# A change to a kernel

A Trainium2 kernel in raw Bass. Each change is traced through the code before it is run; then its result is given, and at the end why.

## The inputs

From the reference program:

~~~python
D_MODEL = 1024
BATCH = 1
SEQ = 512
DEPTH = 1
DEC_BATCH = 8
DEC_SEQ = 8
PAST_LEN = 1024
PAGE_SIZE = 128
N_ATT_HEADS = 16
ATT_HEAD_DIM = 64
N_KV_HEADS = 4
GQA = N_ATT_HEADS // N_KV_HEADS
ATT_WIDTH = N_ATT_HEADS * ATT_HEAD_DIM
KV_WIDTH = 2 * N_KV_HEADS * ATT_HEAD_DIM
BLK = 64
N_SEL = 16
WINDOW = 512
N_BRANCH = 3
Q_BLOCK = 128
N_BUCKETS = 32
MAX_DISTANCE = 128
SSD_HEADS = 16
SSD_HEAD_DIM = 64
SSD_INNER = SSD_HEADS * SSD_HEAD_DIM
SSD_GROUPS = 2
SSD_STATE = 128
CONV_W = 4
CONV_DIM = SSD_INNER + 2 * SSD_GROUPS * SSD_STATE
CHUNK = 128
D_MIX = ATT_WIDTH + SSD_INNER
D_FF = 2816
IN_SPLITS = (ATT_WIDTH, KV_WIDTH, KV_WIDTH, KV_WIDTH, N_BRANCH * N_ATT_HEADS, SSD_INNER, CONV_DIM, SSD_HEADS)
D_IN = ATT_WIDTH + 3 * KV_WIDTH + N_BRANCH * N_ATT_HEADS + SSD_INNER + CONV_DIM + SSD_HEADS
EPS = 1e-6
kernel_name = 'hymba_nsa_ssd_macaron_step'
~~~

The reference program's inputs, by name, type and shape:

~~~text
x_prompt: float32 [1, 512, 1024]
x_sample: float32 [8, 8, 1024]
cache_cmp_kv: float32 [1, 80, 128, 4, 2, 64]
cache_slc_kv: float32 [1, 80, 128, 4, 2, 64]
cache_win_kv: float32 [1, 8, 512, 4, 2, 64]
state_ssm: float32 [1, 8, 16, 64, 128]
state_conv: float32 [1, 8, 3, 1536]
page_table: int32 [8, 8]
rel_table: float32 [32, 16]
ffn1_pre: float32 [1, 1024]
ffn1_post: float32 [1, 1024]
ffn1_w_in: float32 [1, 1024, 5632]
ffn1_w_out: float32 [1, 2816, 1024]
mix_pre: float32 [1, 1024]
mix_post: float32 [1, 1024]
w_in: float32 [1, 1024, 5184]
w_out: float32 [1, 2048, 1024]
att_out_norm: float32 [1, 1024]
cmp_pe: float32 [1, 64, 2, 64]
w_cmp: float32 [1, 64, 2, 64, 64]
conv_w: float32 [1, 4, 1536]
conv_b: float32 [1, 1536]
dt_bias: float32 [1, 16]
a_log: float32 [1, 16]
d_skip: float32 [1, 16]
ssd_norm: float32 [1, 1024]
ffn2_pre: float32 [1, 1024]
ffn2_post: float32 [1, 1024]
ffn2_w_in: float32 [1, 1024, 5632]
ffn2_w_out: float32 [1, 2816, 1024]
~~~

## The kernel

This version passes the check below. Parts that the changes do not touch are left out, as marked.

~~~python
from contextlib import ExitStack
import numpy as np
import concourse.bass as bass
from concourse import mybir
F32 = mybir.dt.float32
I32 = mybir.dt.int32
F32R = mybir.dt.float32r
ALU = mybir.AluOpType
ACT = mybir.ActivationFunctionType
AXX = mybir.AxisListType.X
D_MODEL, SEQ, DEC_BATCH, DEC_SEQ, PAST_LEN, PAGE = 1024, 512, 8, 8, 1024, 128
N_HEADS, HD, N_KV, GQA = 16, 64, 4, 4
ATT_WIDTH, KV_WIDTH = 1024, 512
BLK, WINDOW, N_BUCKETS, MAX_DISTANCE = 64, 512, 32, 128
# ... lines 15 to 20 left out
P = 128
NS = DEC_BATCH * DEC_SEQ
T = SEQ + NS
TILES = [(i * P, P) for i in range(SEQ // P)] + [(SEQ, NS)]
# ... lines 25 to 27 left out
PAGES = PAST_LEN // PAGE
ALL_PAGES = DEC_BATCH * PAGES
# ... lines 30 to 32 left out
XP = XP_S + DEC_BATCH * XP_RUN
# ... lines 34 to 54 left out
def constants():
# ... lines 56 to 66 left out
    block = (2 * (order % PAGES) + order // PAGES).astype(np.float32)
# ... lines 68 to 71 left out
    rows[:NS, 2, :DEC_BATCH] = np.arange(NS)[:, None] // DEC_SEQ == np.arange(DEC_BATCH)[None, :]
    return {"c_hot": hot, "c_squares": squares, "c_rows": rows}
IDENT, TRI, ONES, BTRI, BONES, GROUP = range(6)
def turns(eng, first, count):
    yield 0
    with eng.Fori(1, count if first else count - 1) as i:
        yield i
    if not first:
        yield count - 1
def known(i):
    return isinstance(i, int)
# ... lines 83 to 97 left out
def build(nc, io, out):
    with ExitStack() as ctx:
# ... lines 100 to 120 left out
        kc_all = sb("kc_all", [P, 2, 2, ALL_PAGES])
# ... lines 122 to 127 left out
        arena = sb("arena", [P, AW])
# ... lines 129 to 131 left out
        PS = ctx.enter_context(nc.psum_tensor("PS", [P, 8, 512], F32))
        def at(o, *dims):
            n = int(np.prod(dims))
            assert o + n <= AW, (o, n)
            v = arena[:, o:o + n]
            if len(dims) == 1:
                return v
            names = "abcd"[:len(dims)]
            return v.rearrange("p (" + " ".join(names) + ") -> p " + " ".join(names),
                               **{c: d for c, d in zip(names[1:], dims[1:])})
        ident = sq6[:, IDENT, :]
        scr_r = nc.dram_tensor("scr_r", (N_HEADS, LEN_R), F32)
        scr_o = nc.dram_tensor("scr_o", (N_BRANCH, NS, ATT_WIDTH), F32)
# ... lines 145 to 150 left out
        def setup():
# ... lines 152 to 165 left out
            def load_pages(eng, first, count):
                with eng.Fori(0, count) as j:
                    page = eng.value_load(page_sb[0:1, bass.ds(j + first, 1)], min_val=0, max_val=N_POOL - 1)
                    eng.dma_start(pg[:, bass.ds((j + first) * 512, 512)],
                                  cache[bass.ds(page, 1), :, :].rearrange("a p n -> (a p) n")).then_inc(ld_p, 16)
# ... lines 171 to 179 left out
            with nc.Block() as block:
                @block.sync
                def _(sp):
# ... lines 183 to 190 left out
                    sp.dma_start(xnat[0:NS, 4, :], io["x_sample"].rearrange("b t d -> (b t) d")).then_inc(ld, 16)
# ... lines 192 to 196 left out
                    for half in range(2):
                        for odd in range(2):
                            sp.dma_start(kc_all[64 * odd:64 * odd + 64, :, half, :],
# ... lines 200 to 207 left out
                def _(act):
                    with nc.allow_non_contiguous_dma(reason="rows of 256 bytes; small vectors spread over partitions"):
# ... lines 210 to 222 left out
                        for k, name in enumerate(["dt_bias", "a_log"]):
                            h = io[name]
                            act.dma_start(small[:, k, :], bass.AP(h.tensor, 0, [[0, P], [1, SSD_HEADS]])).then_inc(s_small, 16)
                        for half in range(2):
                            act.dma_start(small[half * 64:half * 64 + 64, 3, 0:8],
                                          bass.AP(io["d_skip"].tensor, half, [[0, 64], [2, 8]])).then_inc(s_small, 16)
# ... lines 229 to 249 left out
                def _(pe):
# ... lines 251 to 282 left out
                    for q in range(4):
                        pe.wait_ge(ld_w[q % 2], 32 * (q // 2 + 1))
                        for j in range(QD):
                            c, d = (QD * q + j) // 64, (QD * q + j) % 64
                            rhs = bass.AP(pg.tensor, pg.offset + c * 64 + d, [pg.ap[0], [P, NCOL]])
# ... lines 288 to 347 left out
        class Norm:
            def __init__(self, tag, src):
                self.src = src
                self.sq, self.acc, self.tot, self.root, self.r = (sem(tag + n) for n in ("_sq", "_acc", "_tot", "_root", "_rstd"))
            def square(self, act, k):
                if k >= 3:
                    act.wait_ge(self.acc, k - 2)
                act.activation(sqr[:, k % 2, :] if k else sacc[:, :], self.src[:, k, :], ACT.Square,
# ... lines 356 to 373 left out
        def project_out(tag, w, kc, x, y, o_round, o_raw, gain, source=None, beside=None):
# ... lines 375 to 381 left out
            with nc.Block() as block:
                @block.sync
                def _(sp):
                    for m in turns(sp, True, KD):
                        for s in range(2):
                            if not known(m):
                                sp.wait_ge(s_l[s], m)
                            sp.dma_start(raw[s], wv[:, s * kp:(s + 1) * kp, bass.ds(m * P, P)]).then_inc(land[s], 16)
# ... lines 390 to 392 left out
                def _(pe):
                    for i in turns(pe, True, KD // 2):
                        for c in range(2):
                            m = 2 * i + c
                            for s in range(2):
                                pe.wait_ge(s_l[s], m + 1)
                                if s == 0 and not (known(m) and m < 2):
                                    pe.wait_ge(ev, m - 1)
                                for k in range(kp):
                                    if source is not None and known(m) and m == 0:
# ... lines 403 to 407 left out
                def _(act):
                    def round_piece(s, m):
                        act.wait_ge(land[s], (m + 1) * 16)
                        if not (known(m) and m == 0):
                            act.wait_ge(mm[s], m)
                        act.copy(ws[s].h, raw[s]).then_inc(s_h[s], 1)
                    for s in range(2):
                        round_piece(s, 0)
                    if source is not None:
                        for k in range(kc):
                            act.copy(x.h[:, k, :], source[:, k, :]).then_inc(s_src_h, 1)
# ... lines 419 to 454 left out
        def copies(sp, m):
            sp.dma_start(scr_t.ap()[bass.ds(2 * m, 2), :, :], scr_r.ap()[bass.ds(2 * m, 2), FIRST_T:FIRST_T + LEN_T].unsqueeze(1)
                         .to_broadcast([2, P, LEN_T])).then_inc(s_tables, 16)
            sp.dma_start(out["s_win_kv"][0, bass.ds(m, 1), 0:WINDOW - DEC_SEQ].rearrange("b t h c d -> b t (h c d)"),
                         io["cache_win_kv"][0, bass.ds(m, 1), DEC_SEQ:WINDOW].rearrange("b t h c d -> b t (h c d)")).then_inc(s_out, 16)
        def ffn(tag, w_in, w_out, pre, post, beside=None):
# ... lines 461 to 473 left out
            with nc.Block() as block:
                @block.sync
                def _(sp):
                    for c in turns(sp, True, KF):
                        for side in range(2):
                            if not known(c):
                                sp.wait_ge(s_l[side], c)
                            sp.dma_start(raw[side], wv[:, :, bass.ds(c * P + side * D_FF, P)]).then_inc(land[side], 16)
                @block.tensor
                def _(pe):
                    nrm.total(pe)
                    for i in turns(pe, True, KF // 2):
                        for j in range(2):
                            c = 2 * i + j
                            for side in range(2):
                                pe.wait_ge(s_l[side], c + 1)
                                if side == 0 and not (known(c) and c < 2):
                                    pe.wait_ge(s_prod, c - 1)
                                for k in range(KD):
                                    if known(c) and c == 0 and side == 0:
# ... lines 494 to 497 left out
                def _(act):
                    def round_piece(side, c):
                        act.wait_ge(land[side], (c + 1) * 16)
                        if not (known(c) and c == 0):
                            act.wait_ge(mm[side], c)
                        act.copy(ws[side].h, raw[side]).then_inc(s_h[side], 1)
# ... lines 504 to 508 left out
                    for k in range(KD):
                        act.wait_ge(s_x, k + 1)
                        act.copy(x.h[:, k, :], xt[k % 3]).then_inc(s_xh, 1)
                    for i in turns(act, False, KF // 2):
                        for j in range(2):
                            c = 2 * i + j
                            last = known(c) and c == KF - 1
# ... lines 516 to 522 left out
                            act.copy(h.h[:, bass.ds(c, 1), :].rearrange("p a n -> p (a n)"), tmp[j]).then_inc(s_hh, 1)
                @block.vector
                def _(dve):
# ... lines 526 to 544 left out
                    for i in turns(dve, False, KF // 2):
                        for j in range(2):
                            c = 2 * i + j
                            last = known(c) and c == KF - 1
# ... lines 549 to 552 left out
                            if not known(c) or c >= 2:
# ... lines 554 to 558 left out
                            row = bass.ds(c, 1)
# ... lines 560 to 564 left out
        O_OT = 0
        O_Q = O_OT + 16 * T
        O_NAT = O_Q + 8 * T
# ... lines 568 to 575 left out
        def mixer_in():
# ... lines 577 to 581 left out
            def load_q(sp, pair, g):
                for e in range(2):
                    sp.dma_start(raw[pair][:, :, 64 * e:64 * e + 64],
                                 w_in[:, :, bass.ds((8 * pair + 4 * e + g) * 64, 64)]).then_inc(land_q[pair], 16)
# ... lines 586 to 590 left out
            with nc.Block() as block:
                @block.sync
                def _(sp):
# ... lines 594 to 604 left out
                    for br in range(3):
# ... lines 606 to 608 left out
                        if br < 2:
                            sdst = [out["s_cmp_kv"], out["s_slc_kv"]][br]
                            sp.dma_start(sdst.rearrange("a b t h c d -> (a b t) (h c d)"), nat[0:NS, br, 4, :]).then_inc(s_out, 16)
                        else:
                            for b in range(DEC_BATCH):
                                sp.dma_start(out["s_win_kv"][0, b, WINDOW - DEC_SEQ:WINDOW].rearrange("t h c d -> t (h c d)"),
                                               nat[b * 8:b * 8 + 8, 2, 4, :]).then_inc(s_out, 16)
                    outs[0] += 3 + 2 + 8 + DEC_BATCH
# ... lines 617 to 638 left out
                def _(act):
# ... lines 640 to 642 left out
                    for k in range(KD):
                        act.wait_ge(s_xn, k + 1)
                        act.copy(xh.h[:, k, :], xn[:, k, :]).then_inc(s_h, 1)
                    u = 0
                    for br in range(3):
                        for i, (t0, n) in enumerate(TILES):
                            act.wait_ge(mm, u + 1)
                            act.copy(nat[0:n, br, i, :], PS[0:n, u % 4, :]).then_inc(ev, 1)
                            u += 1
                @block.vector
                def _(dve):
# ... lines 654 to 664 left out
                    dve.tensor_copy(gdt[0:NS, 4, :], PS[0:NS, 6, 256:320]).then_inc(s_ev2, 1)
# ... lines 666 to 671 left out
            with nc.Block() as block:
                @block.sync
                def _(sp):
                    with nc.allow_non_contiguous_dma(reason="rows of 256 bytes"):
                        with sp.Fori(1, GQA) as g:
# ... lines 677 to 679 left out
                    with sp.Fori(0, NC) as i:
                        for s in range(2):
                            sp.wait_ge(s_l[s], i + GQA)
                            sp.dma_start(raw[s], w_in[:, :, bass.ds(COL_Z + (2 * i + s) * P, P)]).then_inc(land[s], 16)
                @block.tensor
                def _(pe):
                    def chunk(s, n):
                        pe.wait_ge(s_l[s], n + 1)
                        if not (known(n) and n == 0):
# ... lines 689 to 692 left out
                    for g in turns(pe, True, GQA):
# ... lines 694 to 699 left out
                    with pe.Fori(0, NC) as i:
# ... lines 701 to 703 left out
                def _(act):
                    act.dma_start(stn, io["state_conv"].rearrange("a b w n -> (a b w) n")).then_inc(s_in, 16)
                    def round_piece(s, n, land_sem, value):
                        act.wait_ge(land_sem, value)
                        if not (known(n) and n == 0):
                            act.wait_ge(mm[s], n)
                        act.copy(ws[s].h, raw[s]).then_inc(s_h[s], 1)
                    for g in turns(act, True, GQA):
                        for s in range(2):
                            round_piece(s, g, land_q[s], (g + 1) * 32)
                    with act.Fori(0, NC) as i:
# ... lines 715 to 717 left out
                def _(dve):
# ... lines 719 to 724 left out
                    with dve.Fori(0, GQA) as g:
                        for s in range(2):
                            rest_of_piece(s, g + 1)
                            dve.wait_ge(mm[s], g + 1)
                            row = qT[:, bass.ds(4 * s + g, 1), :].rearrange("p a n -> p (a n)")
# ... lines 730 to 735 left out
                    with dve.Fori(0, 4) as i:
                        for s in range(2):
                            rest_of_piece(s, i + (GQA + 1))
                            dve.wait_ge(mm[s], i + (GQA + 1))
                            row = zT[:, bass.ds(2 * i + s, 1), :].rearrange("p a n -> p (a n)")
                            dve.tensor_copy(cut(row), both(2 * s)).then_inc(ev[s], 1)
                    def xbc(i, s):
                        dve.wait_ge(mm[s], i + (GQA + 5))
                        row = xp[:, bass.ds(2 * i + s, 1), :].rearrange("p a n -> p (a n)")
# ... lines 745 to 749 left out
                    with dve.Fori(0, 5) as i:
# ... lines 751 to 755 left out
        def finish_out():
            ynat = at(0, 5, D_MODEL)
            mm, ev = sem("fo_mm"), sem("fo_ev")
            with nc.Block() as block:
# ... lines 760 to 779 left out
                def _(sp):
                    for i in range(5):
# ... lines 782 to 784 left out
                        else:
                            sp.dma_start(out["y_sample"].rearrange("b t d -> (b t) d"), ynat[0:NS, 4, :]).then_inc(s_out, 16)
# ... lines 787 to 847 left out
        def ssd():
# ... lines 849 to 873 left out
            with nc.Block() as block:
                @block.sync
                def _(sp):
                    for b in range(DEC_BATCH):
# ... lines 878 to 883 left out
                    sp.wait_ge(S["hn"], DEC_BATCH)
                    sp.dma_start(s_states[DEC_BATCH - 1], h0[(DEC_BATCH - 1) % 3]).then_inc(s_ho[(DEC_BATCH - 1) % 3], 16)
                    for s in range(3):
                        sp.wait_ge(s_ho[s], 16 * ((DEC_BATCH + 2 - s) // 3))
# ... lines 888 to 892 left out
                def _(pe):
# ... lines 894 to 960 left out
                    n = NS
                    pe.wait_ge(S["cbm"], NC)
                    for b in range(DEC_BATCH):
# ... lines 964 to 989 left out
                def _(act):
# ... lines 991 to 1004 left out
                    for b in range(DEC_BATCH):
# ... lines 1006 to 1008 left out
                        for g in range(2):
                            act.copy(h0t[:, 4 * g:4 * g + 4, :].rearrange("p a b -> p (a b)"), PS[:, 4 + g, :]).then_inc(S["h0c"], 1)
                @block.vector
                def _(dve):
# ... lines 1013 to 1033 left out
                    for c, (t0, n) in enumerate(TILES):
# ... lines 1035 to 1074 left out
                        if sample:
                            for b in range(DEC_BATCH):
# ... lines 1077 to 1088 left out
                            dve.wait_ge(S["yoff"], NC - 1 + DEC_BATCH)
# ... lines 1090 to 1115 left out
                    dve.wait_ge(s_ho[0], 16 * ((DEC_BATCH + 2) // 3))
                    for g in range(2):
                        dve.tensor_copy(h0[0][:, 4 * g:4 * g + 4, :].rearrange("p a b -> p (a b)"), PS[:, 4 + g, :]).then_inc(S["psc"], 1)
        def ssd_gate_norm():
            s_g, s_sq, s_use, s_root, s_r, s_f = (sem("sn_" + n) for n in ("g", "sq", "use", "root", "r", "f"))
            gs = [at(O_XP, T), at(O_XP + T, T)]
            with nc.Block() as block:
# ... lines 1123 to 1134 left out
                def _(act):
# ... lines 1136 to 1141 left out
                    for g in range(2):
                        act.wait_ge(s_use, 4 * g + 4)
                        act.activation(gs[g][:, 0:SEQ], PS[:, 2 * g, :], ACT.Sqrt, bias=eps_sb[:, 0:1]).then_inc(s_root, 1)
                        act.activation(gs[g][:, SEQ:T], PS[:, 2 * g + 1, 0:NS], ACT.Sqrt, bias=eps_sb[:, 0:1]).then_inc(s_root, 1)
                @block.tensor
                def _(pe):
                    for k in range(8):
# ... lines 1149 to 1151 left out
                        pe.matmul(PS[:, 2 * g + 1, 0:NS], sq6[:, ONES, :], sqr[:, k % 2, SEQ:T], start=(k % 4 == 0),
                                  stop=(k % 4 == 3)).then_inc(s_use, 1)
        O_ON = O_Z
        O_SG = O_ON + 5 * ATT_WIDTH
        O_KTN = O_SG + 5 * 48
        O_FREE = O_KTN + 256
        onat, sg, ktn = at(O_ON, 5, ATT_WIDTH), at(O_SG, 5, 48), at(O_KTN, 2, 2, NS)
        def kt_transposes(pe, bank, rows, row0=0):
            for h in range(N_KV):
                c0 = h * P - (HD if h % 2 else 0)
                m = pe.transpose(PS[:, bank, h * P:h * P + rows.shape[0]], rows[:, c0:c0 + P], ident[0:rows.shape[0], 0:rows.shape[0]])
            return m
        def kt_halves(bank, n):
            v = PS[:, bank, :].rearrange("p (a e n) -> p a e n", a=2, e=2)
            return v[0:64, :, 0, 0:n], v[64:P, :, 1, 0:n]
        def compress_prompt():
# ... lines 1168 to 1179 left out
            names = ("mm", "ck", "kc", "t", "vt", "z", "vb", "kt", "ktc", "s", "x", "e", "p", "pt", "ptc", "o", "oc", "dch", "sg")
            S = {n: sem("pc_" + n) for n in names}
            w = io["w_cmp"].rearrange("a l c d e -> (a l) (c d) e")
            with nc.Block() as block:
# ... lines 1184 to 1207 left out
                def _(pe):
                    u = 0
                    for br in range(2):
                        for i, (t0, n) in enumerate(TILES):
                            if u >= 2:
                                pe.wait_ge(S["ktc"], 2 * (u - 1))
                            kt_transposes(pe, 4 + u % 2, nat[0:n, 1 + br, i, :]).then_inc(S["kt"], 1)
                            u += 1
                    for q in range(4):
                        pe.wait_ge(wl[q % 2], 32 * (q // 2 + 1))
                        for j in range(32):
                            c, d = (32 * q + j) // 64, (32 * q + j) % 64
                            for half in range(2):
                                base = nat[64 * half:64 * half + 64, 0, 0:4, :]
                                rhs = bass.AP(base.tensor, base.offset + c * 64 + d, [base.ap[0], [P, 16]])
# ... lines 1223 to 1248 left out
                def _(act):
                    act.activation(sg[:, :, :], gdt[:, :, 0:48], ACT.Sigmoid).then_inc(S["sg"], 1)
                    u = 0
                    for br in range(2):
                        for i, (t0, n) in enumerate(TILES):
                            act.wait_ge(S["kt"], u + 1)
                            lo, hi = kt_halves(4 + u % 2, n)
                            dst = ktp[:, br, :, t0:t0 + n] if i < 4 else ktn[:, br, :, :]
                            act.copy(dst[0:64], lo).then_inc(S["ktc"], 1)
                            act.copy(dst[64:P], hi).then_inc(S["ktc"], 1)
                            u += 1
                    for i in range(4):
# ... lines 1261 to 1265 left out
                        act.copy(pT, PS[:, 2, 0:P]).then_inc(S["ptc"], 1)
                        act.wait_ge(S["o"], i + 1)
                        for g in range(2):
                            act.copy(onat[:, i, 512 * g:512 * g + 512], PS[:, g, :]).then_inc(S["oc"], 1)
# ... lines 1270 to 1295 left out
        def attend_prompt():
# ... lines 1297 to 1312 left out
            with nc.Block() as block:
                @block.sync
                def _(sp):
                    sp.wait_ge(s_tables, 16 * KD)
                    for g in range(GQA):
                        for kv in range(N_KV):
                            if g:
                                sp.wait_ge(S["x"], NU * (g - 1) + 8 * (kv + 1))
                            sp.dma_start(mh[:, kv, :], bass.AP(scr_t, (4 * kv + g) * P * LEN_T + P - 1, [[LEN_T - 1, P], [1, SEQ]])
                                         ).then_inc(s_mh[kv], 16)
                @block.tensor
                def _(pe):
                    with pe.Fori(0, GQA) as g:
# ... lines 1326 to 1359 left out
                def _(act):
                    with act.Fori(0, GQA) as g:
                        base = g * NU
                        def to_sbuf(u):
                            n = (units[u][2] + 1) * P
                            act.wait_ge(S["t"], base + u + 1)
                            if u >= 3:
                                act.wait_ge(S["o"], base + u - 2)
                            act.copy(PT[u % 3][:, 0:n], PS[:, BT + u % 3, 0:n]).then_inc(S["pt"], 1)
                        for u in range(NU):
                            n = (units[u][2] + 1) * P
                            act.wait_ge(S["nm"], base + u + 1)
                            act.activation(Sx[u % 4][:, 0:n], Sx[u % 4][:, 0:n], ACT.Exp, bias=st[:, u % 8, 1:2],
                                           accum_out=st[:, u % 8, 2:3]).then_inc(S["e"], 1)
                            if u:
                                to_sbuf(u - 1)
                        to_sbuf(NU - 1)
                @block.vector
                def _(dve):
                    dve.memset(spare, 0.0).then_inc(S["b"], 1)
                    with dve.Fori(0, GQA) as g:
                        base = g * NU
                        dve.wait_ge(S["b"], base + 1)
                        for pair in range(2):
                            ins = dve.tensor_copy(qg[:, pair, :], qT[:, bass.ds(4 * pair + g, 1), 0:SEQ].rearrange("p a n -> p (a n)"))
                        ins.then_inc(S["qg"], 1)
                        def invert(u):
                            dve.wait_ge(S["e"], base + u + 1)
                            dve.reciprocal(st[:, u % 8, 3:4], st[:, u % 8, 2:3]).then_inc(S["d1"], 1)
                        def finish(u):
                            kv, br, i = units[u]
                            dve.wait_ge(S["d1"], base + u + 1)
                            dve.tensor_tensor(st[:, u % 8, 3:4], st[:, u % 8, 3:4],
                                              sg[:, i, bass.ds((4 * kv + g) * 3 + 1 + br, 1)], ALU.mult).then_inc(S["d2"], 1)
                            dve.wait_ge(S["d2"], base + u + 1)
                            dve.wait_ge(S["o"], base + u + 1)
                            dst = onat[:, i, bass.ds((4 * kv + g) * HD, HD)]
                            dve.scalar_tensor_tensor(dst, PS[:, BO + u % 2, 0:HD], st[:, u % 8, 3:4], dst, ALU.mult, ALU.add
                                                     ).then_inc(S["b"], 1)
                        for u in range(NU):
                            kv, br, i = units[u]
                            n = (i + 1) * P
                            dve.wait_ge(s_mh[kv], (g + 1) * 16)
                            dve.wait_ge(S["s"], base + u + 1)
                            if u >= LAG:
                                invert(u - LAG)
                            else:
                                dve.memset(spare, 0.0)
                            dve.tensor_tensor_reduce(Sx[u % 4][:, 0:n], PS[:, u % 3, 0:n], mh[:, kv, SEQ - n:SEQ], 1.0, 3.0 * MASKED,
                                                     ALU.add, ALU.max, st[:, u % 8, 0:1]).then_inc(S["x"], 1)
                            if u >= LAG:
                                finish(u - LAG)
                            dve.wait_ge(S["x"], base + u + 1)
                            dve.tensor_scalar(st[:, u % 8, 1:2], st[:, u % 8, 0:1], -1.0, None, ALU.mult).then_inc(S["nm"], 1)
                        for u in range(NU - LAG, NU):
                            invert(u)
                            finish(u)
        def attend_sample():
            o = O_FREE
            qbd = at(o, DEC_BATCH, 2, P)
            kt = at(o + 2048, 2, PAST_LEN)
            ktw = at(o + 4096, 2, WINDOW)
            Ss = at(o + 5120, PAST_LEN + NS)
            Sw = at(o + 6208, WINDOW + NS)
            bs = at(o + 6784, PAST_LEN)
            bw = at(o + 7808, WINDOW)
            bn = at(o + 8320, 120)
            cb = at(o + 8440, 2, 120)
            pc = at(o + 8680, 2, ALL_PAGES)
            pcT = at(o + 8808, 2, P)
# ... lines 1430 to 1436 stand in the diff
            pgs = [at(O_OT, PAGES, 512), at(O_NAT, PAGES, 512)]
            pgw = [pgw0, at(O_NAT + 2 * 5 * 512, 4, 512)]
            names = ("bias", "z", "fill", "qbd", "cbz", "qb", "cs", "nmc", "ec", "pn", "pct", "pctc", "kt", "ktc", "ss", "sw",
                     "nms", "nmw", "es", "ew", "tp", "tpc", "ov", "osc", "og", "dch")
            S = {n: sem("sa_" + n) for n in names}
            lp = [sem(f"sa_pg{s}") for s in range(2)]
            lw = [sem(f"sa_pw{s}") for s in range(2)]
            cache = io["cache_slc_kv"].rearrange("a n p h c d -> (a n) p (h c d)")
            win = io["cache_win_kv"].rearrange("a b (i p) h c d -> (a b) p i (h c d)", p=P)
            with nc.Block() as block:
                @block.sync
                def _(sp):
                    with nc.allow_non_contiguous_dma(reason="strided biases of the compressed blocks"):
                        sp.dma_start(bs, bass.AP(scr_r, TOP_R - PAST_LEN, [[LEN_R, N_HEADS], [-1, DEC_SEQ], [1, PAST_LEN]])).then_inc(S["bias"], 16)
                        sp.dma_start(bw, bass.AP(scr_w, TOP_W - WINDOW, [[LEN_W, N_HEADS], [-1, DEC_SEQ], [1, WINDOW]])).then_inc(S["bias"], 16)
                        sp.wait_ge(S["fill"], 2)
                        sp.dma_start(bn[:, 56:64], bass.AP(scr_r, TOP_R, [[LEN_R, N_HEADS], [-1, DEC_SEQ], [1, DEC_SEQ]])).then_inc(S["bias"], 16)
                    def load(s, b):
                        for j in range(PAGES):
                            page = sp.value_load(page_sb[0:1, bass.ds(b * PAGES + j, 1)], min_val=0, max_val=N_POOL - 1)
                            sp.dma_start(pgs[s][:, j, :], cache[bass.ds(page, 1), :, :].rearrange("a p n -> (a p) n")).then_inc(lp[s], 16)
                        sp.dma_start(pgw[s], win[bass.ds(b, 1), :, :, :].rearrange("a p i n -> (a p) i n")).then_inc(lw[s], 16)
                    for s in range(2):
                        load(s, s)
                    with sp.Fori(0, DEC_BATCH // 2 - 1) as i:
                        for s in range(2):
                            sp.wait_ge(S["ov"], i * 2 + (s + 1))
                            load(s, i * 2 + (s + 2))
                @block.gpsimd
                def _(pool):
                    pool.memset(qbd[:, :, :, :], 0.0).then_inc(S["z"], 1)
                    for b in range(DEC_BATCH):
                        pool.wait_ge(S["osc"], b + 1)
                        for br in range(3):
                            pool.dma_start(bass.AP(scr_o, (br * NS + b * DEC_SEQ) * ATT_WIDTH,
                                                   [[HD, N_HEADS], [ATT_WIDTH, DEC_SEQ], [1, HD]]), osb[:, br, :]).then_inc(S["og"], 16)
                    pool.wait_ge(S["og"], 16 * 3 * DEC_BATCH)
# ... lines 1474 to 1514 stand in the diff
                            for half in range(2):
                                m = pe.transpose(PS[0:64, 1, P + half * P:2 * P + half * P], pc[:, half, :], ident)
                            m.then_inc(S["pct"], 1)
# ... lines 1518 to 1523 stand in the diff
                                m = pe.transpose(PS[:, 2, j * P:(j + 1) * P], Sw[:, j * P:(j + 1) * P], ident)
                            m.then_inc(S["tp"], 1)
                            pe.transpose(PS[0:64, 3, 0:P], Sw[:, 512:576], ident)
                            pe.transpose(PS[0:64, 3, P:2 * P], Ss[:, 1024:1088], ident).then_inc(S["tp"], 1)
                            for half in range(2):
                                pe.wait_ge(S["tpc"], i * 8 + (4 * s + half + 1))
                                for j in range(4):
                                    c0 = 512 * half + j * P
                                    m = pe.transpose(PS[:, 2 + half, j * P:(j + 1) * P], Ss[:, c0:c0 + P], ident)
                                m.then_inc(S["tp"], 1)
                            vcols = lambda rows: rows.rearrange("p (h c d) -> p h c d", h=N_KV, c=2)[:, :, 1, :]
                            for j in range(5):
                                v = vcols(pgw[s][:, j, :]) if j < 4 else vcols(nat[0:NS, 2, 4, :])
                                pr = PTw[:, j, :] if j < 4 else PTw[0:NS, 4, :]
                                pe.matmul(PS[:, 6, 0:256], pr, v, start=(j == 0), stop=(j == 4))
                            pe.wait_ge(S["tpc"], i * 8 + (4 * s + 4))
                            for j in range(9):
                                v = vcols(pgs[s][:, j, :]) if j < 8 else vcols(nat[0:NS, 1, 4, :])
                                pr = PTs[:, j, :] if j < 8 else PTs[0:NS, 8, :]
                                m = pe.matmul(PS[:, 7, 256:512], pr, v, start=(j == 0), stop=(j == 8))
                            m.then_inc(S["ov"], 1)
# ... lines 1545 to 1565 stand in the diff
                            act.copy(PTw[0:NS, 4, :], PS[0:NS, 3, 0:P])
                            act.copy(PTs[0:NS, 8, :], PS[0:NS, 3, P:2 * P]).then_inc(S["tpc"], 1)
                            for half in range(2):
                                act.wait_ge(S["tp"], i * 8 + (4 * s + 3 + half))
                                act.copy(PTs[:, 4 * half:4 * half + 4, :].rearrange("p a n -> p (a n)"), PS[:, 2 + half, :]).then_inc(S["tpc"], 1)
                @block.vector
                def _(dve):
                    ch = Chain(dve, S["dch"])
                    dve.memset(bn, MASKED).then_inc(S["fill"], 1)
                    dve.memset(cb[:, :, :], MASKED).then_inc(S["fill"], 1)
                    dve.wait_ge(S["z"], 1)
                    for p in range(2):
                        for e in range(2):
                            src = qT[64 * e:64 * e + 64, 4 * p:4 * p + 4, SEQ:T].rearrange("p g (b t) -> p g b t", t=DEC_SEQ)
                            c0 = (2 * p + e) * 32
                            dst = qbd[64 * e:64 * e + 64, :, p, c0:c0 + 32].rearrange("p b (g t) -> p g b t", t=DEC_SEQ)
                            for g in range(GQA):
                                ins = dve.tensor_copy(dst[:, g], src[:, g])
                    ins.then_inc(S["qbd"], 1)
                    dve.wait_ge(S["qbd"], 1)
                    dve.wait_ge(S["bias"], 16 * 3)
                    ends = bs.rearrange("p (g a l) -> p a g l", a=2, l=BLK)[:, :, :, BLK - 1]
# ... lines 1588 to 1599 stand in the diff
                            ch.link(dve.tensor_reduce(st[:, 0:1], pc[:, :, :].rearrange("p a n -> p (a n)"), AXX, ALU.max))
                            dve.tensor_scalar(st[:, 1:2], st[:, 0:1], 0.1 * MASKED, -1.0, ALU.max, ALU.mult).then_inc(S["nmc"], 1)
                            dve.wait_ge(S["ec"], b2 + (s + 1))
                            ch.link(dve.tensor_scalar(st[:, 2:3], st[:, 2:3], 1e-30, None, ALU.max))
                            ch.link(dve.reciprocal(st[:, 3:4], st[:, 2:3]))
                            dve.tensor_scalar(pc[:, :, :], pc[:, :, :], st[:, 3:4], None, ALU.mult).then_inc(S["pn"], 1)
                            dve.wait_ge(S["sw"], b2 + (s + 1))
                            ch.link(dve.tensor_tensor(Sw[:, 0:512], PS[:, 6, :], bw, ALU.add))
                            ch.link(dve.tensor_tensor(Sw[:, 512:576], PS[:, 0, P + NS:P + 2 * NS], bn[:, bass.ds(off, 64)], ALU.add))
                            ch.link(dve.tensor_reduce(st[:, 4:5], Sw, AXX, ALU.max))
                            dve.tensor_scalar(st[:, 5:6], st[:, 4:5], -1.0, None, ALU.mult).then_inc(S["nmw"], 1)
                            dve.wait_ge(S["pct"], b2 + (s + 1))
                            dve.tensor_copy(pcT[0:64, :, :], PS[0:64, 1, P:3 * P].rearrange("p (a n) -> p a n", a=2)).then_inc(S["pctc"], 1)
                            ch.link(dve.tensor_tensor(sel[:, 0, :], PS[:, 1, 0:16], crow[:, 1, :], ALU.add))
                            ch.link(dve.tensor_reduce(st[:, 12:13], sel[:, 0, :], AXX, ALU.min))
                            ch.link(dve.scalar_tensor_tensor(sel[:, 1, :], sel[:, 0, :], st[:, 12:13], crow[:, 0, :], ALU.is_equal, ALU.mult))
                            ch.link(dve.tensor_reduce(st[:, 13:14], sel[:, 1, :], AXX, ALU.max))
                            ch.link(dve.tensor_scalar(sel[:, 2, :], crow[:, 0, :], st[:, 13:14], MASKED, ALU.is_equal, ALU.mult))
                            dve.wait_ge(S["ss"], b2 + (s + 1))
                            for half in range(2):
                                ch.link(dve.tensor_tensor(Ss[:, 512 * half:512 * half + 512], PS[:, 4 + half, :],
                                                          bs[:, 512 * half:512 * half + 512], ALU.add))
                            ch.link(dve.tensor_tensor(Ss[:, 1024:1088], PS[:, 0, P:P + NS], bn[:, bass.ds(off, 64)], ALU.add))
                            for half in range(2):
                                v = Ss[:, 0:1024].rearrange("p (g a l) -> p g a l", a=2, l=BLK)[:, :, half, :]
# ... lines 1625 to 1630 stand in the diff
                            ch.link(dve.reciprocal(st[:, 11:12], st[:, 10:11]))
                            if not (known(i) and s == 0):
                                dve.wait_ge(S["og"], i * (2 * 48) + 48 * s)
                            dve.wait_ge(S["ov"], b2 + (s + 1))
                            for h in range(N_KV):
                                r = slice(32 * h, 32 * h + 32)
                                dve.tensor_copy(osb[r, 0, :], PS[r, 7, HD * h:HD * h + HD])
                                dve.tensor_scalar(osb[r, 1, :], PS[r, 7, 256 + HD * h:256 + HD * h + HD], st[r, 11:12], None, ALU.mult)
                                ins = dve.tensor_scalar(osb[r, 2, :], PS[r, 6, HD * h:HD * h + HD], st[r, 7:8], None, ALU.mult)
                            ins.then_inc(S["osc"], 1)
                    ch.leave(DEC_BATCH // 2)
        def attention_out():
            og = at(O_Q, 3, N_HEADS, HD)
            junk = at(O_FREE, ATT_WIDTH)
            st = at(O_FREE + 1024, 5, 2)
            S = {n: sem("ao_" + n) for n in ("dch", "sq", "rt", "n", "t", "c", "z", "ld")}
            with nc.Block() as block:
                @block.sync
                def _(sp):
                    sp.dma_start(og[0:NS, :, :, :].rearrange("p r h d -> p r (h d)"),
                                 scr_o.ap().rearrange("r t n -> t r n")).then_inc(S["ld"], 16)
                @block.vector
                def _(dve):
                    ch = Chain(dve, S["dch"])
                    dve.wait_ge(S["ld"], 16)
                    g3 = sg[0:NS, 4, :].rearrange("p (h r) -> p h r", r=3)
                    for br in range(3):
                        ch.link(dve.tensor_tensor(og[0:NS, br, :, :], og[0:NS, br, :, :],
                                                  g3[:, :, br:br + 1].to_broadcast([NS, 16, HD]), ALU.mult))
                    flat = [og[0:NS, br, :, :].rearrange("p h d -> p (h d)") for br in range(3)]
                    ch.link(dve.tensor_tensor(flat[0], flat[0], flat[1], ALU.add))
                    dve.tensor_tensor(onat[0:NS, 4, :], flat[0], flat[2], ALU.add).then_inc(S["z"], 1)
                    for i, (t0, n) in enumerate(TILES):
                        dve.wait_ge(S["rt"], i + 1)
                        ch.link(dve.reciprocal(st[0:n, i, 1:2], st[0:n, i, 1:2]))
                        dve.tensor_scalar(onat[0:n, i, :], onat[0:n, i, :], st[0:n, i, 1:2], None, ALU.mult).then_inc(S["n"], 1)
                    u = 0
                    for i, (t0, n) in enumerate(TILES):
                        for q in range(2):
                            dve.wait_ge(S["t"], u + 1)
                            for j in range(4):
                                k = 4 * q + j
                                ins = dve.tensor_scalar(oT[:, k, t0:t0 + n], PS[:, u % 4, j * P:j * P + n],
                                                        gT[:, 8 * GATT + k:8 * GATT + k + 1], None, ALU.mult)
                            ins.then_inc(S["c"], 1)
                            u += 1
                @block.scalar
                def _(act):
                    for i, (t0, n) in enumerate(TILES):
                        if i == 4:
                            act.wait_ge(S["z"], 1)
                        act.activation(junk[0:n, :], onat[0:n, i, :], ACT.Square, scale=ATT_WIDTH ** -0.5,
                                       accum_out=st[0:n, i, 0:1]).then_inc(S["sq"], 1)
                        act.wait_ge(S["sq"], i + 1)
                        act.activation(st[0:n, i, 1:2], st[0:n, i, 0:1], ACT.Sqrt, bias=eps_sb[0:n, 0:1]).then_inc(S["rt"], 1)
                @block.tensor
                def _(pe):
                    u = 0
                    for i, (t0, n) in enumerate(TILES):
                        pe.wait_ge(S["n"], i + 1)
                        for q in range(2):
                            if u >= 4:
                                pe.wait_ge(S["c"], u - 3)
                            for j in range(4):
                                m = pe.transpose(PS[:, u % 4, j * P:j * P + n], onat[0:n, i, (4 * q + j) * P:(4 * q + j + 1) * P], ident[0:n, 0:n])
                            m.then_inc(S["t"], 1)
                            u += 1
        def mixer_out():
            x = Split("mo_x", O_Q, D_MIX // P, T)
            o = O_Q + 2 * (D_MIX // P) * T
            kp = D_MIX // P // 2
            project_out("mo", io["w_out"].rearrange("a k n -> (a k) n"), D_MIX // P, x, at(o, KD, T), o + KD * T,
# ... lines 1703 to 1744 left out
~~~

## The check

Each version is built for the chip and then run in the instruction-level simulator with its race detector on. The run must end, and the outputs must be finite and agree with the reference within bounds. A version can fail by a data race, a semaphore race, a deadlock, NaN or inf, wrong values, a read of memory that it has not written, or a refusal by the build. The simulator fills memory that was never written with NaN and refuses most reads of bytes that still belong to an earlier tile.

## Change 1, to the kernel above

~~~diff
--- before.py
+++ after.py
@@ -1430,7 +1430,7 @@
             PTs = at(o + 9064, 9, P)
             PTw = at(o + 10216, 5, P)
             osb = at(o + 10856, 3, HD)
-            qb = at(o + 11048, 2, P)
+            qb = [at(o + 11048, 2, P), at(o + 13440, 2, P)]
             pgw0 = at(o + 11304, 4, 512)
             st = at(o + 13352, 24)
             sel = at(o + 13376, 4, 16)
@@ -1474,41 +1474,43 @@
                 @block.tensor
                 def _(pe):
                     pe.wait_ge(S["z"], 1)
-                    for i in turns(pe, True, DEC_BATCH // 2):
+                    def keys(s, i):
+                        first = known(i) and i == 0
+                        for j in range(12):
+                            if j == 0:
+                                pe.wait_ge(lp[s], (i + 1) * (16 * PAGES))
+                            if j == 8:
+                                pe.wait_ge(lw[s], (i + 1) * 16)
+                            if j >= 2:
+                                pe.wait_ge(S["ktc"], i * 48 + (24 * s + 2 * (j - 1)))
+                            elif j == 0 and not first:
+                                pe.wait_ge(S["tpc"], i * 8 + (4 * s - 4))
+                            src = pgs[s][:, j, :] if j < 8 else pgw[s][:, j - 8, :]
+                            kt_transposes(pe, 2 + j % 2, src).then_inc(S["kt"], 1)
+                    keys(0, 0)
+                    for i in turns(pe, False, DEC_BATCH // 2):
                         for s in range(2):
                             b2 = i * 2
                             pe.wait_ge(S["qb"], b2 + (s + 1))
                             for p in range(2):
-                                m = pe.matmul(PS[:, 0, 0:P], qb[:, p, :], kc_all[:, p, :, :].rearrange("p a b -> p (a b)"),
+                                m = pe.matmul(PS[:, 0, 0:P], qb[s][:, p, :], kc_all[:, p, :, :].rearrange("p a b -> p (a b)"),
                                               start=(p == 0), stop=(p == 1))
                             m.then_inc(S["cs"], 1)
-                            for j in range(12):
-                                if j == 0:
-                                    pe.wait_ge(lp[s], (i + 1) * (16 * PAGES))
-                                if j == 8:
-                                    pe.wait_ge(lw[s], (i + 1) * 16)
-                                if j < 2:
-                                    if j == 0 and not (known(i) and s == 0):
-                                        pe.wait_ge(S["tpc"], i * 8 + 4 * s)
-                                else:
-                                    pe.wait_ge(S["ktc"], b2 * 24 + (24 * s + 2 * (j - 1)))
-                                src = pgs[s][:, j, :] if j < 8 else pgw[s][:, j - 8, :]
-                                kt_transposes(pe, 2 + j % 2, src).then_inc(S["kt"], 1)
                             pe.wait_ge(S["ktc"], b2 * 24 + (24 * s + 16))
                             for half in range(2):
                                 for p in range(2):
-                                    pe.matmul(PS[:, 4 + half, :], qb[:, p, :], kt[:, p, 512 * half:512 * half + 512], start=(p == 0), stop=(p == 1))
+                                    pe.matmul(PS[:, 4 + half, :], qb[s][:, p, :], kt[:, p, 512 * half:512 * half + 512], start=(p == 0), stop=(p == 1))
                             pe.wait_ge(S["nmc"], b2 + (s + 1))
                             for p in range(2):
-                                m = pe.matmul(PS[:, 0, P:P + NS], qb[:, p, :], ktn[:, 0, p, :], start=(p == 0), stop=(p == 1))
+                                m = pe.matmul(PS[:, 0, P:P + NS], qb[s][:, p, :], ktn[:, 0, p, :], start=(p == 0), stop=(p == 1))
                             m.then_inc(S["ss"], 1)
                             pe.wait_ge(S["ktc"], b2 * 24 + (24 * s + 24))
                             if not (known(i) and s == 0):
                                 pe.wait_ge(S["osc"], b2 + s)
                             for p in range(2):
-                                pe.matmul(PS[:, 6, :], qb[:, p, :], ktw[:, p, :], start=(p == 0), stop=(p == 1))
+                                pe.matmul(PS[:, 6, :], qb[s][:, p, :], ktw[:, p, :], start=(p == 0), stop=(p == 1))
                             for p in range(2):
-                                m = pe.matmul(PS[:, 0, P + NS:P + 2 * NS], qb[:, p, :], ktn[:, 1, p, :], start=(p == 0), stop=(p == 1))
+                                m = pe.matmul(PS[:, 0, P + NS:P + 2 * NS], qb[s][:, p, :], ktn[:, 1, p, :], start=(p == 0), stop=(p == 1))
                             m.then_inc(S["sw"], 1)
                             pe.wait_ge(S["pn"], b2 + (s + 1))
                             pe.matmul(PS[:, 1, 0:16], sq6[:, GROUP, :], pc[:, :, bass.ds(b2 * 8 + 8 * s, 8)], start=True, stop=True)
@@ -1518,6 +1520,11 @@
                             pe.wait_ge(S["pctc"], b2 + (s + 1))
                             for half in range(2):
                                 m = pe.matmul(PS[:, 7, 0:256], pcT[0:64, half, :], vc_all[:, half, :], start=(half == 0), stop=(half == 1))
+                            if s == 0:
+                                keys(1, i)
+                            elif not (known(i) and i):
+                                keys(0, i + 1)
+                            pe.wait_ge(S["ktc"], b2 * 24 + (24 * s + (24 if known(i) and i and s else 48)))
                             pe.wait_ge(S["ew"], b2 + (s + 1))
                             pe.wait_ge(S["es"], b2 + (s + 1))
                             for j in range(4):
@@ -1545,21 +1552,29 @@
                 @block.scalar
                 def _(act):
                     act.wait_ge(S["z"], 1)
-                    with act.Fori(0, DEC_BATCH // 2) as i:
+                    def keys(which, tiles):
+                        i, s = which
+                        for j in tiles:
+                            act.wait_ge(S["kt"], i * 24 + (12 * s + j + 1))
+                            lo, hi = kt_halves(2 + j % 2, P)
+                            dst = kt[:, :, j * P:(j + 1) * P] if j < 8 else ktw[:, :, (j - 8) * P:(j - 7) * P]
+                            act.copy(dst[0:64], lo).then_inc(S["ktc"], 1)
+                            act.copy(dst[64:P], hi).then_inc(S["ktc"], 1)
+                    keys((0, 0), range(12))
+                    for i in turns(act, False, DEC_BATCH // 2):
                         for s in range(2):
                             b2 = i * 2
                             act.wait_ge(S["nmc"], b2 + (s + 1))
                             act.activation(pc[:, :, :], pc[:, :, :], ACT.Exp, bias=st[:, 1:2], accum_out=st[:, 2:3]).then_inc(S["ec"], 1)
-                            for j in range(12):
-                                act.wait_ge(S["kt"], i * 24 + (12 * s + j + 1))
-                                lo, hi = kt_halves(2 + j % 2, P)
-                                dst = kt[:, :, j * P:(j + 1) * P] if j < 8 else ktw[:, :, (j - 8) * P:(j - 7) * P]
-                                act.copy(dst[0:64], lo).then_inc(S["ktc"], 1)
-                                act.copy(dst[64:P], hi).then_inc(S["ktc"], 1)
                             act.wait_ge(S["nmw"], b2 + (s + 1))
                             act.activation(Sw, Sw, ACT.Exp, bias=st[:, 5:6], accum_out=st[:, 6:7]).then_inc(S["ew"], 1)
+                            more = s == 0 or not (known(i) and i)
+                            if more:
+                                keys((i, 1) if s == 0 else (i + 1, 0), range(8))
                             act.wait_ge(S["nms"], b2 + (s + 1))
                             act.activation(Ss, Ss, ACT.Exp, bias=st[:, 9:10], accum_out=st[:, 10:11]).then_inc(S["es"], 1)
+                            if more:
+                                keys((i, 1) if s == 0 else (i + 1, 0), range(8, 12))
                             act.wait_ge(S["tp"], i * 8 + (4 * s + 1))
                             act.copy(PTw[:, 0:4, :].rearrange("p a n -> p (a n)"), PS[:, 2, :]).then_inc(S["tpc"], 1)
                             act.wait_ge(S["tp"], i * 8 + (4 * s + 2))
@@ -1588,12 +1603,14 @@
                     dve.tensor_copy(cb[:, :, 56:64], ends).then_inc(S["cbz"], 1)
                     dve.wait_ge(S["cbz"], 1)
                     PER = 40
-                    for i in turns(dve, True, DEC_BATCH // 2):
+                    def query(s, b):
+                        dve.tensor_copy(qb[s], qbd[:, bass.ds(b, 1), :, :].rearrange("p a b n -> p (a b) n")).then_inc(S["qb"], 1)
+                    query(0, 0)
+                    for i in turns(dve, False, DEC_BATCH // 2):
                         ch.enter(i, PER)
                         for s in range(2):
                             b2 = i * 2
                             off = 56 - (b2 * 8 + 8 * s)
-                            dve.tensor_copy(qb[:, :, :], qbd[:, bass.ds(b2 + s, 1), :, :].rearrange("p a b n -> p (a b) n")).then_inc(S["qb"], 1)
                             dve.wait_ge(S["cs"], b2 + (s + 1))
                             ch.link(dve.tensor_tensor(pc[:, :, :], PS[:, 0, 0:P].rearrange("p (a n) -> p a n", a=2),
                                                       cb[:, :, bass.ds(off, 64)], ALU.add))
@@ -1625,6 +1642,8 @@
                                 ch.link(dve.tensor_tensor(v, v, sel[:, 2, 8 * half:8 * half + 8].unsqueeze(2).to_broadcast([P, 8, BLK]), ALU.add))
                             ch.link(dve.tensor_reduce(st[:, 8:9], Ss, AXX, ALU.max))
                             dve.tensor_scalar(st[:, 9:10], st[:, 8:9], -1.0, None, ALU.mult).then_inc(S["nms"], 1)
+                            if s == 0 or not (known(i) and i):
+                                query(1 - s, b2 + (s + 1))
                             dve.wait_ge(S["es"], b2 + (s + 1))
                             dve.wait_ge(S["ew"], b2 + (s + 1))
                             ch.link(dve.reciprocal(st[:, 7:8], st[:, 6:7]))
~~~

### Trace

1. The hunks in order.
 - Hunk 1: `qb` becomes two tiles, at `o + 11048` and `o + 13440`, each 2*128 words.
 - Hunk 2 (tensor queue): a function `keys(s, i)` transposes pages through banks 2 and 3. It touches `lp`, `lw`, `ktc`, `tpc` and `kt`. `keys(0, 0)` runs ahead of the loop, the loop becomes `turns(pe, False, DEC_BATCH // 2)`, and query matmuls read `qb[s]`.
 - Hunk 3 (tensor queue): the next batch's `keys` run before the `ew`/`es` waits, with a new `ktc` wait.
 - Hunk 4 (scalar queue): page copies into `kt`/`ktw` move one batch ahead, split 8 + 4 around the `Ss` Exp. The loop becomes `turns(act, False, ...)`.
 - Hunk 5 (vector queue): `query(s, b)` fills `qb`. The loop becomes `turns(dve, False, ...)`.
 - Hunk 6 (vector queue): the next `query` follows the `nms` increment.

2. Layout of `qb`. `sel = at(o + 13376, 4, 16)` ends at o + 13440, exactly where the second `qb` begins; that tile ends at o + 13696. The first ends at 11304, where `pgw0` starts. No printed tile overlaps. `AW` is left out, so the assertion in `at` cannot be evaluated; growth is 1 KiB per partition.

3. What `turns` yields. With `first` true and count 4 it gives the integer 0, then a register over 1..3. With `first` false it gives the integer 0, a register over 1..2, then the integer 3. So on the tensor and vector queues `known(i)` is now true at i = 3 as well as at i = 0. Every `known(i)` test in these bodies has to be re-read.

4. `keys` on the tensor queue, banks 2 and 3. Does `keys(1, 0)` need a `tpc` wait? `first = known(i) and i == 0` skips it, and no `tp` transpose has run by then. Batch 0's copies out of these banks are covered by `pe.wait_ge(S["ktc"], b2 * 24 + (24 * s + 24))`, value 24, before the window matmuls.
 - Middle: `keys(0, 2)`, run in i = 1, s = 1, waits `tpc` >= 16 - 4 = 12, the four increments of each of batches 0, 1 and 2.
 - `keys(1, 3)` waits 24, the total of batches 0 to 5.
 - The new wait after `keys` asks 48i + 24s + 48, so all of the next batch's copies precede the `tp` transposes. At i = 3, s = 1 it asks 144 + 24 + 24 = 192 = 8 * 24, the total. These counts close.

5. Can the new order deadlock? Scalar copies of tiles 0..7 need `kt`, incremented after the tensor queue passes `pctc`. `pctc` needs `pct` and earlier vector work, with `ec` and `nmw` already served. After tile 7 the scalar queue waits `nms`, which depends on `ss`, issued earlier. Tensor tile 10 waits for tile 8's copies (18 counts past the batch's base), and those follow the `es` activation, which needs only `nms`. Loads: `keys(0, i+1)` needs `lp[0]` at (i+2)*128; that load follows `ov` >= 2i + 1, reached at the end of (i, 0), one batch before. No cycle.

6. Overwrite of `kt`/`ktw` by the next batch's copies. The current batch's matmuls read them before `sw`; the scalar copies follow `nmw`, which the vector queue issues after waiting `sw`. The Trainium skill's TensorEngine page says matmuls complete in program order, so one increment on the last covers the group. Closed.

7. `qb[1 - s]` is rewritten after `nms`. Its last readers are the previous batch's query matmuls, ending at that batch's `sw`, already waited by the vector queue. The first fill, `query(0, 0)`, follows the `z` and `qbd` waits. Counts: batch b is the (b+1)th increment, and the tensor queue waits `b2 + (s + 1)`. It closes.

8. `known` test on the tensor queue: `if not (known(i) and s == 0): pe.wait_ge(S["osc"], b2 + s)`. At i = 3, s = 0 the test is now false, so the wait for `osc` >= 6 is gone. Can batch 6's write to bank 6 meet batch 5's vector reads of bank 6? Earlier in the same body stands `pe.wait_ge(S["nmc"], b2 + (s + 1))`, value 7. The seventh `nmc` is issued by the vector queue after batch 5's `osc` group and after an intervening dependency on `cs`. The skill's PSUM page calls VectorE strict FIFO, so this `nmc` stands behind those reads. The lost wait has a substitute here.

9. `known` test on the vector queue: `if not (known(i) and s == 0): dve.wait_ge(S["og"], i * (2 * 48) + 48 * s)`. It guards `osb` before the three writes `osb[r, 0, :]`, `osb[r, 1, :]`, `osb[r, 2, :]`. By hand:
 - i = 0, s = 0 (batch 0): skipped, and nothing has read `osb` yet.
 - i = 0, s = 1: 48.
 - i = 1: 96, 144.
 - i = 2: 192, 240.
 - i = 3, s = 0 (batch 6): `known(3)` is true and s is 0, so the wait of 288 is skipped.
 - i = 3, s = 1: 336.
 In the earlier loop i = 3 was a register, so 288 was waited for.

10. Is batch 5's read of `osb` finished some other way before batch 6 writes? The gpsimd queue runs `pool.wait_ge(S["osc"], b + 1)` with b = 5, then starts three DMAs from `osb[:, br, :]`, each adding 16 to `og`. There is one `osb`, at `o + 10856`, with no second slot. The only waits on `og` are the vector one and the pool queue's final `pool.wait_ge(S["og"], 16 * 3 * DEC_BATCH)`. Nothing that batch 6 waits for (`cs`, `ec`, `sw`, `pct`, `ss`, `es`, `ew`, `ov`) is incremented by the pool queue or these DMAs. The last `og` value seen by the vector queue is 240, in batch 5, covering batches 0 to 4. The skill's DMA page says only the full completion increment shows that a DMA has finished. So the DMA reads of batch 5 and the vector writes of batch 6 touch the same bytes with no order between them.

11. Remaining places. `ch.enter(i, PER)` now receives an integer 3; `Chain` is left out, so it is not judged. `not (known(i) and i)` is true at i = 0 and false at i = 3, so no ninth query or key set is made. In the scalar body `more` uses the same test and agrees with the tensor side: 12 key tiles per batch for 8 batches.

12. Weighing. The moved keys and queries balance in counts and order. The fault comes from the changed loop form: the peeled last turn satisfies a guard meant for the first turn, which drops the `og` wait of 288. Timing may well let the DMA finish first, leaving values right, but no chain of semaphores orders the pair on any schedule, and the race detector looks for exactly that. The unseen `AW` and `Chain` leave a small risk of an earlier refusal. The forecast is a data race on `osb` between batch 5's output DMAs and batch 6's vector writes.

Verdict before the run: it fails with a data race (chance of passing: 4 in 100).

### Result

The version failed with a data race.

~~~text
RaceCondition: Single-core race (core 0)
WRITE(arena) without proper synchronization with prior op READ(arena) that updates sa_og to 256, but this WRITE only waited on sa_og >= 240 since its last clear or decrement (128 increments before that are not counted). The prior op is SDMA packets on SWDGE queue 0 (qPoolDynamic) engines 0,1,2,3,4,5,6,7,8,9,10,11,12,13,14,15 (#15 on engine 0).
Prior Instruction I-7406 :  PL DMACopy wait:S[sa_osc]>=6 out=[dt.float32@scr_o_set+40960:[[64, 16], [1024, 8], [1, 64]]] in=[dt.float32@arena_set+38296:[[43600, 128], [1, 1], [1, 64]]] queue=qPoolDynamic mode=Copy oob_is_err=True cce_op=AluOpType.bypass single_packet=False ant_dge_precooked=False  update:S[sa_og]+=16
Current Instruction I-9136 : DVE TensorCopy wait:S[sa_ov]>=7 out=[dt.float32@arena_set+38296:[[43600, 32], [1, 64]]] in=[dt.float32@PS_set+3584:[[4096, 32], [1, 64]]] 
~~~

## Trying a fix

Steps 9 and 10 found it: `sa_og` 256 is the first output DMA of batch 5 reading `osb`; 240 is that batch's own wait, the last before batch 6 writes. Both `known(i) and s == 0` guards must name turn 0; the `osc` guard has the same slip.

~~~diff
--- before.py
+++ after.py
@@ -1506,5 +1506,5 @@
                             m.then_inc(S["ss"], 1)
                             pe.wait_ge(S["ktc"], b2 * 24 + (24 * s + 24))
-                            if not (known(i) and s == 0):
+                            if not (known(i) and i == 0 and s == 0):
                                 pe.wait_ge(S["osc"], b2 + s)
                             for p in range(2):
@@ -1649,5 +1649,5 @@
                             ch.link(dve.reciprocal(st[:, 7:8], st[:, 6:7]))
                             ch.link(dve.reciprocal(st[:, 11:12], st[:, 10:11]))
-                            if not (known(i) and s == 0):
+                            if not (known(i) and i == 0 and s == 0):
                                 dve.wait_ge(S["og"], i * (2 * 48) + 48 * s)
                             dve.wait_ge(S["ov"], b2 + (s + 1))
~~~

At i = 3, s = 0 the vector queue waits for `og` >= 288, which is 48 for each of batches 0 to 5, and the tensor queue for `osc` >= 6. Both counts come from earlier batches, so neither wait can close a cycle. No space is added. The failing run had reached batch 6 with the peeled turn; only a fault in the last two batches could still be hidden. Chance of passing: 93 in 100.

The patched version passed the check.

The run confirms that the two edits together clear the race and that the whole check passes; the patched version was not run on a chip. The patch cures the fault and keeps the early keys and queries.

The message shows that the `og` wait was needed. It does not show that the `osc` guard "must name turn 0": step 8 names a substitute for that wait. "only a fault in the last two batches" is too narrow: later stages and the output comparison were also untested.

## Why change 1 failed

A guard that means "not the first turn" has to test for turn 0, because "index is known" stands for it only while no other turn is peeled. Before the change `turns(dve, True, ...)` made 0 the only integer.

A chip could meet the fault too: with no wait for the full `og` increments of batch 5, its DMAs may send batch 6's values to batch 5's rows.

The trace in hindsight. Steps 9 and 10 decided it, and the message bears them out.

Step 8 noticed the same slip on the tensor queue and closed it through `nmc` >= 7. That rests on VectorE order. The failing run reported no race on bank 6, although the write that it reported waits for `ov` >= 7, which the tensor queue increments after batch 6's matmuls into that bank. The patched version restores the `osc` wait, so it does not test the substitute.

Steps 2 and 11 left `AW` and `Chain` open. The patched version passes with both as they stand.

To carry over. When another turn of a loop, such as the last, is peeled so that its index becomes a Python integer, recheck each guard that uses "index is known" to mean "first turn", and recount the waits it drops on that turn.
